# Expert output (y) phase: exchange of the weight low-half split and the activation low-half split between the Vector and GpSimd engines

A Trainium2 kernel in raw Bass, reviewed for correctness before it was run.

## The reference

~~~python
import math
import jax, jax.numpy as jnp
from jax import lax
import numpy as np
D_MODEL = 1024
BATCH = 1
SEQ = 512
DEPTH = 2
DEC_BATCH = 8
DEC_SEQ = 1
PAST_LEN = 2048
PAGE_SIZE = 128
N_MIXERS = 2
N_GMLP = (DEPTH + 1) // 2
N_ATT = DEPTH // 2
CHUNK = 128
GMLP_WIDTH = 2 * D_MODEL
GMLP_GROUPS = 8
GMLP_GROUP_DIM = GMLP_WIDTH // GMLP_GROUPS
N_HEADS = 16
HEAD_DIM = D_MODEL // N_HEADS
N_KV_HEADS = 4
GROUP = N_HEADS // N_KV_HEADS
IDX_HEADS = 8
IDX_DIM = 64
TOPK_MAX = 256
Q_BLOCK = 128
ROPE_THETA = 10000.0
IDX_SCALE = (IDX_DIM ** -0.5) * (IDX_HEADS ** -0.5)
ATT_SIZES = (N_HEADS * HEAD_DIM, N_KV_HEADS * HEAD_DIM, N_KV_HEADS * HEAD_DIM,
             IDX_HEADS * IDX_DIM, IDX_DIM, IDX_HEADS)
ATT_PROJ = sum(ATT_SIZES)
PEER_HEADS = 8
N_KEYS = 128
N_EXPERTS = N_KEYS * N_KEYS
PEER_TOPK = 16
PEER_KEY_DIM = 256
PEER_HALF = PEER_KEY_DIM // 2
PEER_BLOCK = 128
EPS = 1e-6
kernel_name = "gmlp_dsa_peer_hybrid_step"
def _rms(x, g):
    xf = x.astype(jnp.float32)
    y = xf * lax.rsqrt(jnp.mean(xf * xf, axis=-1, keepdims=True) + EPS)
    return (y * g.astype(jnp.float32)).astype(x.dtype)
def _rope(x, pos):
    half = x.shape[-1] // 2
    inv = jnp.exp(-math.log(ROPE_THETA) * jnp.arange(half, dtype=jnp.float32) / half)
    ang = pos.astype(jnp.float32)[:, None] * inv[None, :]
    cos = jnp.cos(ang)[:, None, :]
    sin = jnp.sin(ang)[:, None, :]
    xf = x.astype(jnp.float32)
    x1, x2 = xf[..., :half], xf[..., half:]
    return jnp.concatenate([x1 * cos - x2 * sin, x2 * cos + x1 * sin], axis=-1).astype(x.dtype)
def _gmlp_mix(h, w_in, v_g, w_s, b_s, w_out):
    B, T, _ = h.shape
    uv = h @ w_in
    u, v = uv[..., :GMLP_WIDTH], uv[..., GMLP_WIDTH:]
    v = _rms(v, v_g)
    n_chunks = -(-T // CHUNK)
    pad = n_chunks * CHUNK - T
    vp = jnp.pad(v, ((0, 0), (0, pad), (0, 0))).reshape(B, n_chunks, CHUNK, GMLP_GROUPS, GMLP_GROUP_DIM)
    causal = jnp.tril(jnp.ones((CHUNK, CHUNK), dtype=bool))
    ws = jnp.where(causal, w_s, 0)
    mixed = jnp.einsum('gts,bcsgd->bctgd', ws, vp) + b_s.T[None, None, :, :, None]
    mixed = mixed.reshape(B, n_chunks * CHUNK, GMLP_WIDTH)[:, :T]
    return (u * mixed) @ w_out, v
def _att_project(h, w_in, qn_g, kn_g, ikn_g, pos):
    B, T, _ = h.shape
    p = h @ w_in
    splits = [int(s) for s in np.cumsum(ATT_SIZES)[:-1]]
    q, k, v, qi, ki, wi = jnp.split(p, splits, axis=-1)
    q = _rope(_rms(q.reshape(B, T, N_HEADS, HEAD_DIM), qn_g), pos)
    k = _rope(_rms(k.reshape(B, T, N_KV_HEADS, HEAD_DIM), kn_g), pos)
    v = v.reshape(B, T, N_KV_HEADS, HEAD_DIM)
    qi = _rope(qi.reshape(B, T, IDX_HEADS, IDX_DIM), pos)
    ki = _rope(_rms(ki, ikn_g)[:, :, None, :], pos)[:, :, 0]
    return q, k, v, qi, ki, wi
def _sparse_attend(q, qi, wi, ki_all, q_pos, n_keep, gather_kv):
    B, Tq = q.shape[0], q.shape[1]
    s = jax.nn.relu(jnp.einsum('bthd,bsd->bths', qi, ki_all))
    score = jnp.einsum('bths,bth->bts', s, wi).astype(jnp.float32) * IDX_SCALE
    key_pos = jnp.arange(ki_all.shape[1])
    admissible = key_pos[None, :] <= q_pos[:, None]
    score = jnp.where(admissible[None], score, -jnp.inf)
    _, idx = lax.top_k(score, n_keep)
    sel_ok = idx <= q_pos[None, :, None]
    k_sel, v_sel = gather_kv(idx)
    qg = q.reshape(B, Tq, N_KV_HEADS, GROUP, HEAD_DIM)
    logits = jnp.einsum('bthgd,btnhd->bthgn', qg, k_sel).astype(jnp.float32) * (HEAD_DIM ** -0.5)
    logits = jnp.where(sel_ok[:, :, None, None, :], logits, -jnp.inf)
    prob = jax.nn.softmax(logits, axis=-1).astype(v_sel.dtype)
    o = jnp.einsum('bthgn,btnhd->bthgd', prob, v_sel)
    return o.reshape(B, Tq, N_HEADS * HEAD_DIM)
def _take_rows(a, idx):
    return jax.vmap(lambda ab, ib: ab[ib])(a, idx)
def _att_prompt(h, w_in, qn_g, kn_g, ikn_g, w_out):
    B, S, _ = h.shape
    pos = jnp.arange(S)
    q, k, v, qi, ki, wi = _att_project(h, w_in, qn_g, kn_g, ikn_g, pos)
    n_keep = min(TOPK_MAX, S // 4)
    nb = S // Q_BLOCK
    def gather(idx):
        return _take_rows(k, idx), _take_rows(v, idx)
    def blocks(a):
        return a.reshape((B, nb, Q_BLOCK) + a.shape[2:]).swapaxes(0, 1)
    def one_block(args):
        qb, qib, wib, posb = args
        return _sparse_attend(qb, qib, wib, ki, posb, n_keep, gather)
    o = lax.map(one_block, (blocks(q), blocks(qi), blocks(wi), pos.reshape(nb, Q_BLOCK)))
    o = o.swapaxes(0, 1).reshape(B, S, N_HEADS * HEAD_DIM)
    return o @ w_out, k, v, ki
def _att_sample(h, ck, cv, cik, page_table, w_in, qn_g, kn_g, ikn_g, w_out):
    B, T, _ = h.shape
    pos = PAST_LEN + jnp.arange(T)
    q, k, v, qi, ki, wi = _att_project(h, w_in, qn_g, kn_g, ikn_g, pos)
    n_pages = PAST_LEN // PAGE_SIZE
    ki_past = cik[page_table].reshape(B, n_pages * PAGE_SIZE, IDX_DIM)
    ki_all = jnp.concatenate([ki_past, ki], axis=1)
    n_keep = min(TOPK_MAX, (PAST_LEN + T) // 4)
    def gather(idx):
        is_new = (idx >= PAST_LEN)[..., None, None]
        past = jnp.minimum(idx, PAST_LEN - 1)
        phys = jnp.take_along_axis(page_table, (past // PAGE_SIZE).reshape(B, -1), axis=1).reshape(idx.shape)
        off = past % PAGE_SIZE
        new = jnp.clip(idx - PAST_LEN, 0, T - 1)
        k_sel = jnp.where(is_new, _take_rows(k, new), ck[phys, off])
        v_sel = jnp.where(is_new, _take_rows(v, new), cv[phys, off])
        return k_sel, v_sel
    o = _sparse_attend(q, qi, wi, ki_all, pos, n_keep, gather)
    return o @ w_out, k, v, ki
def _peer(h, w_q, sub_k1, sub_k2, expert_u, expert_v):
    shape = h.shape
    x = h.reshape(-1, D_MODEL)
    n = x.shape[0]
    nb = -(-n // PEER_BLOCK)
    xp = jnp.pad(x, ((0, nb * PEER_BLOCK - n), (0, 0))).reshape(nb, PEER_BLOCK, D_MODEL)
    def one_block(xb):
        q = (xb @ w_q).reshape(PEER_BLOCK, PEER_HEADS, 2, PEER_HALF)
        s1 = jnp.einsum('thd,kd->thk', q[:, :, 0], sub_k1).astype(jnp.float32)
        s2 = jnp.einsum('thd,kd->thk', q[:, :, 1], sub_k2).astype(jnp.float32)
        v1, i1 = lax.top_k(s1, PEER_TOPK)
        v2, i2 = lax.top_k(s2, PEER_TOPK)
        cand = (v1[..., :, None] + v2[..., None, :]).reshape(PEER_BLOCK, PEER_HEADS, PEER_TOPK * PEER_TOPK)
        cand_idx = (i1[..., :, None] * N_KEYS + i2[..., None, :]).reshape(PEER_BLOCK, PEER_HEADS, PEER_TOPK * PEER_TOPK)
        top_s, top_pos = lax.top_k(cand, PEER_TOPK)
        eidx = jnp.take_along_axis(cand_idx, top_pos, axis=-1)
        gate = jax.nn.softmax(top_s, axis=-1)
        u = expert_u[eidx]
        act = jax.nn.gelu(jnp.einsum('thkd,td->thk', u, xb))
        vv = expert_v[eidx]
        return jnp.einsum('thk,thkd->td', (gate * act).astype(vv.dtype), vv)
    y = lax.map(one_block, xp).reshape(-1, D_MODEL)[:n]
    return y.reshape(shape)
def setup_inputs(seed: int = 0) -> dict:
    key = jax.random.key(seed)
    ks = jax.random.split(key, 24)
    n_pages = PAST_LEN // PAGE_SIZE
    n_used = DEC_BATCH * n_pages
    n_pool = (5 * n_used + 3) // 4
    f32 = jnp.float32
    def nrm(k, shape, scale):
        return jax.random.normal(k, shape, f32) * scale
    def gain(k, shape):
        return 1.0 + 0.02 * jax.random.normal(k, shape, f32)
    page_table = jax.random.permutation(ks[0], n_pool)[:n_used].reshape(DEC_BATCH, n_pages).astype(jnp.int32)
    return {
        "x_prompt": nrm(ks[1], (BATCH, SEQ, D_MODEL), 1.0),
        "x_sample": nrm(ks[2], (DEC_BATCH, DEC_SEQ, D_MODEL), 1.0),
        "cache_k": nrm(ks[3], (N_ATT, n_pool, PAGE_SIZE, N_KV_HEADS, HEAD_DIM), 1.0),
        "cache_v": nrm(ks[4], (N_ATT, n_pool, PAGE_SIZE, N_KV_HEADS, HEAD_DIM), 1.0),
        "cache_idx_k": nrm(ks[5], (N_ATT, n_pool, PAGE_SIZE, IDX_DIM), 1.0),
        "page_table": page_table,
        "norm_mix_g": gain(ks[6], (DEPTH, D_MODEL)),
        "norm_ffn_g": gain(ks[7], (DEPTH, D_MODEL)),
        "gmlp_w_in": nrm(ks[8], (N_GMLP, D_MODEL, 2 * GMLP_WIDTH), D_MODEL ** -0.5),
        "gmlp_v_g": gain(ks[9], (N_GMLP, GMLP_WIDTH)),
        "gmlp_w_s": nrm(ks[10], (N_GMLP, GMLP_GROUPS, CHUNK, CHUNK), CHUNK ** -0.5),
        "gmlp_b_s": gain(ks[11], (N_GMLP, GMLP_GROUPS, CHUNK)),
        "gmlp_w_out": nrm(ks[12], (N_GMLP, GMLP_WIDTH, D_MODEL), 0.5 * GMLP_WIDTH ** -0.5),
        "att_w_in": nrm(ks[13], (N_ATT, D_MODEL, ATT_PROJ), D_MODEL ** -0.5),
        "att_q_norm_g": gain(ks[14], (N_ATT, HEAD_DIM)),
        "att_k_norm_g": gain(ks[15], (N_ATT, HEAD_DIM)),
        "att_idx_k_norm_g": gain(ks[16], (N_ATT, IDX_DIM)),
        "att_w_out": nrm(ks[17], (N_ATT, N_HEADS * HEAD_DIM, D_MODEL), (N_HEADS * HEAD_DIM) ** -0.5),
        "peer_w_q": nrm(ks[18], (DEPTH, D_MODEL, PEER_HEADS * PEER_KEY_DIM), D_MODEL ** -0.5),
        "peer_sub_k1": nrm(ks[19], (DEPTH, N_KEYS, PEER_HALF), PEER_HALF ** -0.5),
        "peer_sub_k2": nrm(ks[20], (DEPTH, N_KEYS, PEER_HALF), PEER_HALF ** -0.5),
        "peer_u": nrm(ks[21], (DEPTH, N_EXPERTS, D_MODEL), D_MODEL ** -0.5),
        "peer_v": nrm(ks[22], (DEPTH, N_EXPERTS, D_MODEL), 0.1),
    }
def reference(x_prompt, x_sample, cache_k, cache_v, cache_idx_k, page_table,
              norm_mix_g, norm_ffn_g,
              gmlp_w_in, gmlp_v_g, gmlp_w_s, gmlp_b_s, gmlp_w_out,
              att_w_in, att_q_norm_g, att_k_norm_g, att_idx_k_norm_g, att_w_out,
              peer_w_q, peer_sub_k1, peer_sub_k2, peer_u, peer_v):
    xp, xs = x_prompt, x_sample
    kp_l, vp_l, ip_l, ks_l, vs_l, is_l, cv_l = [], [], [], [], [], [], []
    for layer in range(DEPTH):
        a = layer // N_MIXERS
        hp = _rms(xp, norm_mix_g[layer])
        hs = _rms(xs, norm_mix_g[layer])
        if layer % N_MIXERS == 0:
            op, _ = _gmlp_mix(hp, gmlp_w_in[a], gmlp_v_g[a], gmlp_w_s[a], gmlp_b_s[a], gmlp_w_out[a])
            os_, v_rows = _gmlp_mix(hs, gmlp_w_in[a], gmlp_v_g[a], gmlp_w_s[a], gmlp_b_s[a], gmlp_w_out[a])
            cv_l.append(v_rows)
        else:
            op, kp, vp, ip = _att_prompt(hp, att_w_in[a], att_q_norm_g[a], att_k_norm_g[a],
                                         att_idx_k_norm_g[a], att_w_out[a])
            os_, ksm, vsm, ism = _att_sample(hs, cache_k[a], cache_v[a], cache_idx_k[a], page_table,
                                             att_w_in[a], att_q_norm_g[a], att_k_norm_g[a],
                                             att_idx_k_norm_g[a], att_w_out[a])
            kp_l.append(kp); vp_l.append(vp); ip_l.append(ip)
            ks_l.append(ksm); vs_l.append(vsm); is_l.append(ism)
        xp = xp + op
        xs = xs + os_
        xp = xp + _peer(_rms(xp, norm_ffn_g[layer]), peer_w_q[layer], peer_sub_k1[layer],
                        peer_sub_k2[layer], peer_u[layer], peer_v[layer])
        xs = xs + _peer(_rms(xs, norm_ffn_g[layer]), peer_w_q[layer], peer_sub_k1[layer],
                        peer_sub_k2[layer], peer_u[layer], peer_v[layer])
    new_k_prompt = jnp.stack(kp_l)
    new_v_prompt = jnp.stack(vp_l)
    new_idx_k_prompt = jnp.stack(ip_l)
    new_k_sample = jnp.stack(ks_l)
    new_v_sample = jnp.stack(vs_l)
    new_idx_k_sample = jnp.stack(is_l)
    new_chunk_v_sample = jnp.stack(cv_l)
    return (xp, xs, new_k_prompt, new_v_prompt, new_idx_k_prompt,
            new_k_sample, new_v_sample, new_idx_k_sample, new_chunk_v_sample)
_drawn_inputs = setup_inputs
def setup_inputs(seed=0):
    import zlib
    import numpy as np
    out = dict(_drawn_inputs(seed))
    spreads = {}
    factors = {'norm_ffn_g': 4.304,
     'gmlp_v_g': 2.776,
     'gmlp_b_s': 3.549,
     'att_q_norm_g': 8.0,
     'att_k_norm_g': 2.892}
    for name, (base, spread) in spreads.items():
        noise = np.random.default_rng([zlib.crc32(name.encode()), seed]).standard_normal(out[name].shape)
        drawn = base * np.exp(spread * noise) if base else spread * noise
        out[name] = __import__('jax').numpy.asarray(drawn.astype(out[name].dtype))
    for name, factor in factors.items():
        out[name] = (out[name] * factor).astype(out[name].dtype)
    return out
~~~

## The kernel before

This version passed the check below.

Parts that the change does not touch are left out, as marked.

~~~python
import math
from contextlib import ExitStack
import numpy as np
import concourse.bass as bass
from concourse import mybir
F32 = mybir.dt.float32
F32R = mybir.dt.float32r
BF16 = mybir.dt.bfloat16
U32 = mybir.dt.uint32
I32 = mybir.dt.int32
ALU = mybir.AluOpType
ACT = mybir.ActivationFunctionType
AX = mybir.AxisListType.X
P = 128
D = 1024
KC = D // P
TP, TS = 512, 8
T = TP + TS
HT = T // 2
NB = 5
BLOCK = [(b * P, P) for b in range(4)] + [(TP, TS)]
EPS = 1e-6
WIDTH = 2 * D
VT = WIDTH // P
GROUPS = 8
NHEAD, NKV, HD, IH = 16, 4, 64, 8
PH, NK, TOPK = 8, 128, 16
HTN = 2 * PH
SLOTS = PH * TOPK
TG = 16
ND = 448
NSG = (TP - ND) // TG
NG = ND // TG
NDB = TP // P
SR = PH * TS
RB = 4
GRP = 8
LOW = -3.0e38
PHASES = [("v_in", VT), ("u_in", VT), ("w_out", VT), ("q0", HTN), ("s0", NK), ("y0", NK),
          ("att", 20), ("ao", 8), ("q1", HTN), ("s1", NK), ("y1", NK)]
BASE = {}
N_SLABS = 0
# ... lines 43 to 45 left out
LEN = dict(PHASES)
DVE_TILES = {}
# ... lines 48 to 51 left out
MIX_AFTER = [[]] * 4 + [[0], [1], [2], [3], [4], [5], [6, 7], [8], [9, 10], [11, 12], [13], [14, 15]]
ACT_TILES = {"s0": 0, "s1": NK}
# ... lines 54 to 59 left out
OUTS = {"yT": (P, KC, T), "chunk_v": (TS, WIDTH), "kT": (HD, NKV, T), "vT": (P, 2, T), "kiT": (HD, T)}
TILES = [("ki", 0), ("wi", 0)] + [("qi", j) for j in range(4)] + [("k", j) for j in range(NKV)] + [
    ("q", j) for j in range(8)] + [("v", j) for j in range(2)]
NORMED = {"ki": 2, "k": 1, "q": 0}
ROPED = {"ki", "k", "q", "qi"}
PAST, PAGES, NPOOL = 2048, 16, 160
SK = PAST + 1
UNIT = 4
NU = PAGES // UNIT
UK = UNIT * P
IDX_SCALE = (HD ** -0.5) * (IH ** -0.5)
KEEP_P, KEEP_S = 128, 256
LANES = P // TS
ITEMS = 4 * NHEAD
DIGITS = 32 // 4 + 3
STEPS = NU * TS
OUT = -1.0e30
def build(nc, a, outs, layers=2):
    LAST_L = layers - 1
    stop_slab = N_SLABS if layers == 2 else BASE["att"]
    es = ExitStack()
    with es:
        def sem(name):
            return es.enter_context(nc.semaphore(name))
        START = 16512
# ... lines 85 to 180 left out
        HG = TG // 2
# ... lines 182 to 287 left out
        acc = es.enter_context(nc.psum_tensor("acc", [P, 2, 2, 512], F32))
        misc = es.enter_context(nc.psum_tensor("misc", [P, 4, 512], F32))
        act_d = [nc.dram_tensor(f"act_d{l}", [NK, P, ND], F32).ap() for l in range(2)]
        gate_d = [nc.dram_tensor(f"gate_d{l}", [NG, P, NK, TG], F32).ap() for l in range(2)]
        route_d = [nc.dram_tensor(f"route_d{l}", [NSG, TG, 3, PH, TOPK], F32).ap() for l in range(2)]
# ... lines 293 to 353 left out
        TAIL = 2 * TOPK - 8
        Y_FIRST = 2 * TOPK - TAIL
        STEPS_OF = [min(P, ND - b * P) // HG for b in range(NDB)]
        N_CONST = 10
        N_ATT = 13
        @block.sync
        def _(sp):
            def load(n, r):
                sp.dma_start(raw[r][:], a["slabs"][n].rearrange("p (c m) -> p c m", c=KC)).then_inc(
                    raw_loaded[r], 16)
            sp.dma_start(x[:], a["xT"]).then_inc(x_loaded, 16)
            for r in range(4):
                load(r, r)
            def next_load(q, r):
                sp.wait_ge(hi_done, q * 4 + (r - 3))
                sp.wait_ge(lo_done, q * 4 + (r - 3))
                load(q * 4 + r, r)
            def loads(first, last):
# ... lines 372 to 374 left out
            def peer_loads(l, last):
# ... lines 376 to 378 left out
                def step(q, r):
                    next_load(q + (q0 + 1), r)
                    n = q * 4 + r
                    sp.wait_ge(acc_free_act, n + (l * NK + 3))
                    sp.dma_start(act_d[l][n], gelu[:, r % 2, :]).then_inc(act_stored[r % 2], 16)
                def steps(count):
# ... lines 385 to 436 left out
        def _(pe):
            def slab(n, r, par, m_hi, m_lo, start=True, stop=True, free=None, made=None):
                pe.wait_ge(hi_done, n + 1)
                pe.wait_ge(lo_done, n + 1)
                if free is not None:
                    pe.wait_ge(*free)
                for c in range(KC):
                    if made is not None:
                        made(c)
                    for w, m in ((w_hi[r], m_hi), (w_hi[r], m_lo), (w_lo[r], m_hi)):
                        for half in range(2):
                            last = pe.matmul(acc[:, par, half, 0:HT], w[:, c, :],
                                             m(c)[:, half * HT:(half + 1) * HT],
                                             start=start and c == 0 and w is w_hi[r] and m is m_hi,
                                             stop=stop and c == KC - 1 and w is w_lo[r])
                last.then_inc(slab_done, 1)
            def dense(n, r, par, m_hi, m_lo, free, made=None):
                pe.wait_ge(hi_done, n + 1)
                pe.wait_ge(lo_done, n + 1)
                pe.wait_ge(*free)
                for c in range(KC):
                    for w, m in ((w_hi[r], m_hi), (w_hi[r], m_lo), (w_lo[r], m_hi)):
                        last = pe.matmul(acc[:, 0, par, 0:ND], w[:, c, :], m(c)[:, 0:ND],
                                         start=c == 0 and w is w_hi[r] and m is m_hi,
                                         stop=c == KC - 1 and w is w_lo[r])
                last.then_inc(slab_done, 1)
            def norm(k):
                for c in range(KC):
# ... lines 465 to 516 left out
            def out_steps(m, first=False):
                for par in range(2):
                    for kh in range(2):
                        slab(m * 2 + (BASE["w_out"] + 2 * par + kh), kh, par,
                             lambda c: g_hi[:, kh * KC + c, :], lambda c: g_lo[:, kh * KC + c, :],
                             start=kh == 0, stop=kh == 1,
                             free=(acc_free_dve, m + (DVE_TILES["w_out"] + par + 1)) if kh == 0 else None,
                             made=(lambda c: pe.wait_ge(g_lo_done, kh * KC + c + 1)) if first and par == 0 else None)
            out_steps(0, True)
            with pe.Fori(2, 8, 2) as m:
# ... lines 527 to 536 left out
            def peer(l):
# ... lines 538 to 566 left out
                for b, (t0, w) in enumerate(BLOCK[:NDB]):
                    B = l * NDB + b
# ... lines 569 to 619 left out
                def y_group(j, par):
                    for c in range(GRP):
                        m_hi = lambda k: y_hi[par][:, k, :]
                        m_lo = lambda k: y_lo[par][:, k, :]
                        if c == 0:
                            pe.wait_ge(y_lo_done, j * GRP + (W0 + GRP))
                        dense(j * GRP + (base + c), c % 2, c % 2, m_hi, m_lo,
                              free=(acc_free_dve, j * GRP + (DVE_TILES[f"y{l}"] + c + 1)))
# ... lines 628 to 806 left out
            norm(1)
            linear("q0", 1)
            peer(0)
            if layers == 2:
# ... lines 811 to 817 left out
        def _(act):
# ... lines 819 to 822 left out
            def split(q, r, first=False):
                act.wait_ge(raw_loaded[r], q * 16 + 16)
                if not first:
                    act.wait_ge(slab_done, q * 4 + (r - 1))
                act.activation(w_hi[r % 2][:], raw[r][:], ACT.Copy).then_inc(hi_done, 1)
            def ahead(q, r, last=False):
                if not last:
                    split(q + 1 if r == 3 else q, (r + 1) % 4)
# ... lines 831 to 857 left out
            def v_steps(q, first):
                for r in range(4):
                    ahead(q, r)
                    if not (first and r == 0):
                        m = q * 4 + (r - 1)
                        par = (r + 1) % 2
# ... lines 864 to 887 left out
            for f in range(VT):
                n = BASE["u_in"] + f
                ahead(n // 4, n % 4)
            for f in range(VT):
                if f == 0:
                    act.wait_ge(vnorm_done, NB)
                    act.dma_start(outs["chunk_v"], vtok[0:TS, 4, :]).then_inc(vout, 16)
                    act.wait_ge(slab_done, BASE["w_out"])
                act.wait_ge(g_done, f + 1)
                act.activation(g_hi[:, f, :], u[:, f, :], ACT.Copy).then_inc(g_hi_done, 1)
            def plain(phase, last=False):
                q0 = BASE[phase] // 4
                with act.Fori(q0, q0 + LEN[phase] // 4, 1) as q:
                    for r in range(4):
                        ahead(q, r)
            plain("w_out")
            norm(1, lambda c: (acc_free_dve, DVE_TILES["w_out"] + c + 3))
            plain("q0")
            def peer(l):
                q0 = BASE[f"s{l}"] // 4
                B0 = BASE[f"s{l}"]
                done = [0]
                H0 = l * 2 * NG
                def s_step(q, r):
                    ahead(q + q0, r)
                    n = q * 4 + r
                    par = r % 2
                    act.wait_ge(slab_done, n + (B0 + 1))
                    act.wait_ge(act_stored[par], (q * 2 + (l * NK // 2 + r // 2 + 1)) * 16)
                    act.activation(gelu[:, par, :], acc[:, 0, par, 0:ND], ACT.Gelu_apprx_tanh).then_inc(acc_free_act, 1)
                def s_only(count):
                    with act.Fori(done[0] // 4, (done[0] + count) // 4, 1) as q:
# ... lines 920 to 929 left out
                J = NK // GRP
                W0 = l * NK
                def load_group(j, par):
                    act.dma_start(abuf[par][:], act_d[l][bass.ds(j * GRP, GRP)].rearrange("i p t -> p i t")).then_inc(
                        group_loaded[par], 16)
                    act.dma_start(gbuf[par][:], gate_d[l][:, :, bass.ds(j * GRP, GRP), :].rearrange(
                        "n p i t -> p n i t")).then_inc(group_loaded[par], 16)
                def load_first():
                    for par in range(2):
                        act.wait_ge(act_stored[par], (l * NK // 2 + 2 * GRP // 2 + 1) * 16)
                        act.wait_ge(gate_stored[par], ((l + 1) * NG // 2 + 1) * 16)
                    load_group(0, 0)
                    load_group(1, 1)
                def hi_part(j, c, par):
                    act.wait_ge(y_mult, j * GRP + (W0 + c + 1))
                    act.activation(y_hi[par][:, c, 0:ND], abuf[par][:, c, :], ACT.Copy).then_inc(y_hi_done, 1)
                act.wait_ge(s_sc_done, l + 1)
                act.activation(scS[0:SR], acc[0:SR, 0, 1, 0:2 * P].rearrange("p (s i) -> p s i", s=2),
                               ACT.Copy).then_inc(s_sc_taken, 1)
                for b, (t0, w) in enumerate(BLOCK[:NDB]):
                    B = l * NDB + b
# ... lines 951 to 968 left out
                    act.wait_ge(routeT_done, B + 1)
                    wd = min(w, ND - t0)
                    act.activation(idxT[:, :, t0:t0 + wd],
                                   misc[:, 2, 0:2 * P].rearrange("p (k t) -> p k t", k=2)[:, :, 0:wd],
# ... lines 973 to 998 left out
                group_act(0)
                s_only(NK - 4 - done[0])
                q = done[0] // 4
                for r in range(4):
# ... lines 1003 to 1006 left out
                for j in range(J):
                    par = j % 2
                    if j + 2 < J:
                        act.wait_ge(y_lo_done, W0 + (j + 1) * GRP)
                        load_group(j + 2, par)
                    for c in range(GRP):
                        n = j * GRP + c
                        ahead(yq0 + n // 4, n % 4, last=l == LAST_L and n == NK - 1)
                        if j + 1 < J:
                            if c == 0:
                                act.wait_ge(slab_done, j * GRP + BASE[f"y{l}"])
                            hi_part(j + 1, c, 1 - par)
                        if n % 32 == Y_FIRST % 32 + TOPK and n // 32 < NSG - 1:
                            group_act(n // 32 + 1)
                        if n % 32 == Y_FIRST % 32 + 1 and n // 32 < NSG:
                            group_out(n // 32)
            def attention():
                base = BASE["att"]
                q0 = base // 4
                n_norm = [0]
                def after(s):
# ... lines 1028 to 1042 left out
                for s in range(20):
                    ahead(q0 + s // 4, s % 4)
                    if TILES[s][0] in NORMED:
                        act.wait_ge(traw_done, sum(k in ROPED for k, _ in TILES[:s]) + 1)
# ... lines 1047 to 1057 left out
                def take_products(u, n):
# ... lines 1059 to 1066 left out
                    act.activation(logits[:, u * UK:u * UK + n], misc[:, 2 + (u % 2), 0:n], ACT.Copy).then_inc(
                        s_log_taken, 1)
                act.wait_ge(slab_done, base + 20)
                act.dma_start(behind[:], a["behind"].partition_broadcast(P)).then_inc(behind_loaded, 16)
                for k in range(STEPS):
# ... lines 1072 to 1078 left out
                    if k % TS == TS - 1:
                        act.wait_ge(unit_used, 4 + k + 1)
                        take_products(k // TS, UK)
                    if k % 2 == 0 and 2 <= k and k + 3 < STEPS:
                        load_unit(k + 3)
                act.wait_ge(s_new_done, 1)
# ... lines 1085 to 1117 left out
                for i in range(ITEMS + 4):
                    if i >= NHEAD + 3 and (i - 3) % NHEAD == 0:
                        b = (i - 3) // NHEAD - 1
                        for k in range(2):
# ... lines 1122 to 1155 left out
        def _(dve):
# ... lines 1157 to 1161 left out
            def norm(k):
# ... lines 1163 to 1168 left out
                for c in range(0, KC, 2):
# ... lines 1170 to 1173 left out
                    dve.tensor_tensor(h_lo[:, c, :], sq[:, c, :], h_hi[:, c, :].bitcast(F32),
                                      ALU.subtract).then_inc(h_lo_even, 1)
            def halves(t):
                return t.rearrange("p (h t) -> p h t", h=2)
# ... lines 1178 to 1184 left out
            def v_steps(n, first):
                for r in range(4):
                    dve.wait_ge(slab_done, n + r + 1)
                    if not first or r >= 2:
                        dve.wait_ge(vtr_done, n + r - 1)
                    dve.tensor_copy(halves(vT[:, r % 2, :]), acc[:, r % 2, :, 0:HT]).then_inc(acc_free_dve, 1)
# ... lines 1191 to 1216 left out
            for f in range(VT):
                n = BASE["u_in"] + f
                dve.wait_ge(slab_done, n + 1)
                dve.tensor_copy(halves(u[:, f, :]), acc[:, n % 2, :, 0:HT]).then_inc(acc_free_dve, 1)
                dve.wait_ge(acc_free_dve, DVE_TILES["u_in"] + f + 3)
                for g in MIX_AFTER[f]:
                    mixed(g)
            for f in range(VT):
                dve.wait_ge(g_hi_done, f + 1)
                dve.tensor_tensor(g_lo[:, f, :], u[:, f, :], g_hi[:, f, :].bitcast(F32), ALU.subtract).then_inc(
                    g_lo_done, 1)
            for m in range(8):
                dve.wait_ge(slab_done, BASE["w_out"] + 2 * m + 2)
                dve.tensor_tensor(halves(x[:, m, :]), halves(x[:, m, :]), acc[:, m % 2, :, 0:HT], ALU.add).then_inc(
                    acc_free_dve, 1)
            norm(1)
            def q_tiles(l):
                with dve.Fori(0, HTN // 2, 1) as i:
                    for r in range(2):
                        dve.wait_ge(slab_done, i * 2 + (BASE[f"q{l}"] + r + 1))
                        dve.tensor_copy(halves(qT[:, bass.ds(i * 2 + r, 1), :].squeeze(1)),
                                        acc[:, r, :, 0:HT]).then_inc(acc_free_dve, 1)
# ... lines 1239 to 1252 left out
            def chosen(w, heads, values, scratch, kv, ki, kf, sums, sums2, tv, tp, td, rw, rwf, pick, out, exp_in):
# ... lines 1254 to 1263 left out
                dve.tensor_tensor(td[0:w], tv[0:w], tv[0:w, :, 0:1].to_broadcast([w, heads, TOPK]),
                                  ALU.subtract).then_inc(exp_in, 1)
                dve.tensor_scalar(rw[0:w, 0], tp[0:w], 4, None, ALU.logical_shift_right).then_inc(dve_step, step.up())
                dve.tensor_scalar(rw[0:w, 1], tp[0:w], 15, None, ALU.bitwise_and).then_inc(dve_step, step.up())
# ... lines 1268 to 1291 left out
            def routing(l, b):
                t0, w = BLOCK[b]
                B = l * NDB + b
# ... lines 1295 to 1301 left out
            def sample_routing(l):
                dve.wait_ge(s_sc_taken, l + 1)
                chosen(SR, 1, scS, workS, keyvS, keyiS, keyfS, candS, cworkS, topvS, toppS, topdS, rowS, rowfS, hotS,
                       routeS, s_gate_in)
                dve.scalar_tensor_tensor(expert[0:SR], routeS[0:SR, 0, 0], float(NK), routeS[0:SR, 1, 0], ALU.mult,
                                         ALU.add).then_inc(expert_done, 1)
            def sample_dot(l, k):
# ... lines 1309 to 1357 left out
            def group_add(l, g):
                dve.wait_ge(p_y_done, l * NSG + g + 1)
                t0 = ND + g * TG
                dve.tensor_tensor(x[:, :, t0:t0 + TG], x[:, :, t0:t0 + TG],
                                  misc[:, 2, 0:KC * TG].rearrange("p (c t) -> p c t", c=KC), ALU.add).then_inc(
# ... lines 1363 to 1372 left out
            def peer(l):
# ... lines 1374 to 1386 left out
                for b, (t0, w) in enumerate(BLOCK[:NDB]):
                    B = l * NDB + b
# ... lines 1389 to 1400 left out
                        dve.wait_ge(h_rows_taken, l + 1)
                        dve.tensor_copy(count_row, iota[:]).then_inc(dve_step, step.up())
                        dve.wait_ge(dve_step, step.at)
                    dve.wait_ge(slotT_done, B + 1)
                    if b == 3:
                        dve.wait_ge(s_y_done, l + 1)
                        dve.tensor_tensor(x[:, :, TP:T], x[:, :, TP:T],
                                          acc[:, 1, 0, 0:KC * TS].rearrange("p (c t) -> p c t", c=KC),
                                          ALU.add).then_inc(s_y_added, 1)
                        dve.tensor_tensor(h_sp[:], h_hi[:, :, ND:TP].bitcast(F32), h_lo[:, :, ND:TP].bitcast(F32),
                                          ALU.add).then_inc(dve_step, step.up())
                        dve.wait_ge(dve_step, step.at)
                        group_rows(l, 0)
                    for r in range(STEPS_OF[b]):
                        half = H0 + t0 // HG + r
                        one_hots(half, t0 + r * HG, r % 2, half < 2)
                        if b == 1:
                            sample_dot(l, r)
                        if b == 2:
                            sample_value(l, r)
                        if b == 3 and r == 3:
                            dve.wait_ge(p_route_loaded, 16 * NSG * PH * (l + 1))
                            dve.scalar_tensor_tensor(expertP[:], routeP[:, :, 0], float(NK), routeP[:, :, 1], ALU.mult,
                                                     ALU.add).then_inc(p_expert_done, 1)
                    if b == 1:
                        dve.wait_ge(rows_used, l * 2 * TOPK + TOPK)
                        dve.sem_inc(dots_done, 1)
                    if b == 2:
                        dve.wait_ge(rows_used, (l + 1) * 2 * TOPK)
                        dve.sem_inc(v_sum_done, 1)
                W0 = l * NK
                J = NK // GRP
                GL0 = l * (J // 2)
                def weigh(j, c):
                    par = j % 2
                    if c == 0:
                        dve.wait_ge(group_loaded[par], 32 * (GL0 + j // 2 + 1))
                    dve.tensor_tensor(abuf[par][:, c, :].rearrange("p (n t) -> p n t", t=TG),
                                      abuf[par][:, c, :].rearrange("p (n t) -> p n t", t=TG),
                                      gbuf[par][:, :, c, :], ALU.mult).then_inc(y_mult, 1)
                def low_part(j, c):
                    par = j % 2
                    dve.wait_ge(y_hi_done, W0 + j * GRP + c + 1)
                    dve.tensor_tensor(y_lo[par][:, c, 0:ND], abuf[par][:, c, :], y_hi[par][:, c, 0:ND].bitcast(F32),
                                      ALU.subtract).then_inc(y_lo_done, 1)
                def sparse(i):
                    g, k = divmod(i, 2 * TOPK)
                    if k < TOPK:
                        group_dot(l, g, k)
                    else:
                        group_value(l, g, k - TOPK)
                    if k == TOPK and g + 1 < NSG:
                        group_rows(l, g + 1)
                for i in range(TOPK):
                    sparse(i)
                for c in range(GRP):
                    weigh(0, c)
                for c in range(GRP):
                    sparse(TOPK + c)
                    low_part(0, c)
                for n in range(NK):
                    j, c = divmod(n, GRP)
                    if j + 1 < J:
                        if c == 0:
                            weigh(j + 1, 0)
                        if c + 1 < GRP:
                            weigh(j + 1, c + 1)
                    if TAIL + n < NSG * 2 * TOPK:
                        sparse(TAIL + n)
                    if j + 1 < J:
                        low_part(j + 1, c)
                    if n % 32 == 18 and n // 32 < NSG:
                        group_add(l, n // 32)
                    dve.wait_ge(slab_done, BASE[f"y{l}"] + n + 1)
                    dve.wait_ge(acc_free_dve, DVE_TILES[f"y{l}"] + n + 2 - GRP + 1)
                    dve.tensor_tensor(x[:, c, 0:ND], x[:, c, 0:ND], acc[:, 0, c % 2, 0:ND],
                                      ALU.add).then_inc(acc_free_dve, 1)
            def attention():
                base = BASE["att"]
                n_norm, n_rot = [0], [0]
                dve.wait_ge(att_loaded, 16 * N_ATT)
                dve.wait_ge(h_lo_even, 3 * KC // 2)
                dve.wait_ge(h_lo_odd, 3 * KC // 2)
                dve.memset(qiM[:], 0.0).then_inc(dve_step, step.up())
                dve.memset(qM[:], 0.0).then_inc(dve_step, step.up())
                dve.wait_ge(dve_step, step.at)
                dve.sem_inc(sel_ready, 1)
                def after(s):
                    kind, j = TILES[s]
                    par = s % 2
                    if kind not in ROPED:
                        return
                    if kind in NORMED:
                        dve.wait_ge(hs_done, n_norm[0] + 1)
                        dve.tensor_scalar(halves(ms_h[:]), misc[:, 0:2, 0:HT], 1.0 / HD, EPS, ALU.mult,
                                          ALU.add).then_inc(hs_taken, 1)
                    n = n_rot[0]
                    dve.wait_ge(rot_done, n + 1)
                    dve.tensor_tensor(halves(rb[:]), acc[:, par, :, 0:HT], halves(sinT[:]), ALU.mult).then_inc(
                        acc_free_dve, 1)
                    dve.wait_ge(acc_free_dve, DVE_TILES["att"] + s + 3)
                    dve.wait_ge(ra_done, n + 1)
                    if kind in NORMED:
                        dve.tensor_tensor(ra[n % 2][:], ra[n % 2][:], rb[:], ALU.add).then_inc(ra_used, 1)
                        dve.wait_ge(rms_h_done, n_norm[0] + 1)
                        r = rms_h[n_norm[0] % 2]
                        dve.reciprocal(r[:], r[:]).then_inc(rrms_done, 1)
                        n_norm[0] += 1
                    else:
                        dve.tensor_tensor(dest[kind](j), ra[n % 2][:], rb[:], ALU.add).then_inc(ra_used, 1)
                        dve.wait_ge(ra_used, n + 1)
                        dve.sem_inc(rope_done, 1)
                    dve.wait_ge(ra_used, n + 1)
                    n_rot[0] += 1
                for s in range(20):
                    kind, j = TILES[s]
                    par = s % 2
                    dve.wait_ge(slab_done, base + s + 1)
                    src = acc[:, par, :, 0:HT]
                    if kind in NORMED:
# ... lines 1521 to 1660 left out
                def output(i):
                    b, h = divmod(i, NHEAD)
                    dve.wait_ge(exp_done, i + 1)
                    if b and h == 0:
                        dve.wait_ge(oT_done, 2 * b)
                    dve.reciprocal(rinv[:, i:i + 1], psums[:, i:i + 1]).then_inc(dve_step, step.up())
# ... lines 1667 to 1670 left out
                for i in range(ITEMS + 4):
                    if i >= NHEAD + 3 and (i - 3) % NHEAD == 0:
                        b = (i - 3) // NHEAD - 1
                        for k in range(2):
                            dve.wait_ge(oT_hi, 2 * b + k + 1)
                            part = h_hi[:, 4 * k:4 * k + 4, b * P:(b + 1) * P]
                            dve.tensor_tensor(h_lo[:, 4 * k:4 * k + 4, b * P:(b + 1) * P],
                                              acc[:, 1, k, :].rearrange("p (k t) -> p k t", t=P), part.bitcast(F32),
                                              ALU.subtract).then_inc(oT_lo, 1)
                    if i < ITEMS:
                        biased(i)
                    if 3 <= i < ITEMS + 3:
                        output(i - 3)
                dve.wait_ge(oS_done, 1)
                dve.tensor_tensor(h_lo[:, :, TP:T], oS[:], h_hi[:, :, TP:T].bitcast(F32), ALU.subtract).then_inc(
                    oS_done, 1)
                for m in range(8):
                    dve.wait_ge(slab_done, BASE["ao"] + m + 1)
                    dve.tensor_tensor(halves(x[:, m, :]), halves(x[:, m, :]), acc[:, m % 2, :, 0:HT], ALU.add).then_inc(
                        acc_free_dve, 1)
# ... lines 1691 to 1700 left out
        def _(pool):
            def split(q, r, first=False):
                pool.wait_ge(hi_done, q * 4 + (r + 1))
                if not first:
                    pool.wait_ge(slab_done, q * 4 + (r - 1))
                pool.tensor_tensor(w_lo[r % 2][:], raw[r][:], w_hi[r % 2][:].bitcast(F32), ALU.subtract).then_inc(
                    lo_done, 1)
            def ahead(q, r, last=False):
                if not last:
                    split(q + 1 if r == 3 else q, (r + 1) % 4)
            def plain(q0, count):
                with pool.Fori(q0, q0 + count, 1) as q:
                    for r in range(4):
                        ahead(q, r)
            def norm(k):
                for c in range(1, KC, 2):
                    pool.wait_ge(h_hi_done, k * KC + c + 1)
                    pool.tensor_tensor(h_lo[:, c, :], sq[:, c, :], h_hi[:, c, :].bitcast(F32),
                                       ALU.subtract).then_inc(h_lo_odd, 1)
            split(0, 0, first=True)
            norm(0)
            for r in range(4):
                ahead(0, r)
            plain(1, BASE["q0"] // 4 - 1)
            norm(1)
            plain(BASE["q0"] // 4, HTN // 4)
            def peer(l):
                q0 = BASE[f"s{l}"] // 4
                done = 0
                def fetch(of, l, k, j):
                    if j >= 2:
                        pool.wait_ge(rows_used, j - 1)
                    pool.indirect_dma_start(out=rows[k % 2][0:SR, :], out_offset=None, in_=a[f"{of}{l}"],
                                            in_offset=bass.IndirectOffsetOnAxis(ap=expert[0:SR, k:k + 1], axis=0)).then_inc(
                        rows_loaded[k % 2], 16)
                for b in range(NDB):
                    if b not in (1, 2):
                        plain(q0 + done // 4, 3 + STEPS_OF[b] // 4)
                        done += 12 + STEPS_OF[b]
                        continue
                    j0 = l * 2 * TOPK + (TOPK if b == 2 else 0)
                    of = "u" if b == 1 else "v"
                    plain(q0 + done // 4, 2)
                    if b == 1:
                        pool.wait_ge(expert_done, l + 1)
                    fetch(of, l, 0, j0)
                    fetch(of, l, 1, j0 + 1)
                    done += 8
                    plain(q0 + done // 4, 1)
                    done += 4
                    for r in range(P // HG):
                        ahead(q0 + (done + r) // 4, r % 4)
                        if r < TOPK - 2:
                            fetch(of, l, r + 2, j0 + r + 2)
                    done += P // HG
                def group_fetch(i):
                    g, k = divmod(i, 2 * TOPK)
                    n = l * NSG * 2 * TOPK + i
                    if n >= RB:
                        pool.wait_ge(p_rows_used, n - RB + 1)
                    of = "u" if k < TOPK else "v"
                    pool.indirect_dma_start(out=rows_p[n % RB][:], out_offset=None, in_=a[f"{of}{l}"],
                                            in_offset=bass.IndirectOffsetOnAxis(
                                                ap=expertP[:, g, k % TOPK:k % TOPK + 1], axis=0)).then_inc(
                        p_rows_loaded[n % RB], 16)
                fetched = 0
                for n in range(done, 2 * NK):
                    ahead(q0 + n // 4, n % 4, last=l == LAST_L and n == 2 * NK - 1)
                    if n == done:
                        pool.wait_ge(p_expert_done, l + 1)
                        for par in range(2):
                            pool.wait_ge(gate_stored[par], ((l + 1) * NG // 2 + 1) * 16)
                    while fetched < min(n - done + 3, NSG * 2 * TOPK):
                        group_fetch(fetched)
                        fetched += 1
            peer(0)
            if layers == 2:
                pool.wait_ge(acc_free_dve, DVE_TILES["att"] + 2)
                for dst, src in ((cosT, "cos"), (sinT, "sin"), (rot, "rot"), (headones, "headones"), (again, "again"),
                                 (cbias, "cbias"), (sel8, "sel8"), (e64, "e64"), (e8, "e8"), (lanes, "lanes"),
                                 (lane_step, "lane_step"), (lane_sum, "lane_sum"),
                                 (table, "table")):
                    pool.dma_start(dst[:], a[src]).then_inc(att_loaded, 16)
                norm(2)
                n_ra, n_rms = [0], [0]
                normed = {}
                def scale(s):
                    if s in normed:
                        n, m = normed[s]
                        kind, j = TILES[s]
                        pool.wait_ge(ra_used, n + 1)
                        pool.wait_ge(rrms_done, m + 1)
                        pool.tensor_tensor(dest[kind](j), ra[n % 2][:], rms_h[m % 2][:], ALU.mult).then_inc(rrms_used, 1)
                        pool.wait_ge(rrms_used, m + 1)
                        pool.sem_inc(rope_done, 1)
                for s in range(20):
                    ahead(BASE["att"] // 4 + s // 4, s % 4)
                    scale(s - 2)
                    kind, j = TILES[s]
                    if kind in ROPED:
                        n = n_ra[0]
                        pool.wait_ge(traw_done, n + 1)
                        if n >= 2:
                            pool.wait_ge(ra_used, n - 1)
                        pool.tensor_tensor(ra[n % 2][:], traw[s % 2][:], cosT[:], ALU.mult).then_inc(ra_done, 1)
                        if kind in NORMED:
                            normed[s] = n, n_rms[0]
                            n_rms[0] += 1
                        n_ra[0] += 1
                scale(18)
                scale(19)
                plain(BASE["ao"] // 4, 2)
                norm(3)
                plain(BASE["q1"] // 4, HTN // 4)
                peer(1)
                pool.wait_ge(kv_out, 48)
            pool.wait_ge(acc_free_dve, DVE_TILES[f"y{LAST_L}"] + NK + 2)
            pool.dma_start(outs["yT"], x[:]).then_inc(stored, 16)
            pool.wait_ge(stored, 16)
            pool.wait_ge(vout, 16)
def _slabs(w):
    n = w.shape[1] // P
# ... lines 1823 to 1829 left out
def rotary():
# ... lines 1831 to 1838 left out
    return np.tile(np.cos(ang), (4, 1)).astype(f), np.tile(np.sin(ang), (4, 1)).astype(f), swap
def layout(i, layers=2):
# ... lines 1841 to 1844 left out
    for l in range(layers):
        if l == 1:
            slabs += att_slabs(i)
        slabs.append(_slabs(np.asarray(i["peer_w_q"])[l]))
        slabs.append(np.asarray(i["peer_u"])[l].reshape(P, NK, KC, P).transpose(1, 3, 2, 0).reshape(NK, P, D))
        slabs.append(np.asarray(i["peer_v"])[l].reshape(P, NK // GRP, GRP, KC, P).transpose(1, 3, 0, 2, 4).reshape(
            NK, P, D))
    xs = np.concatenate([np.asarray(i["x_prompt"])[0], np.asarray(i["x_sample"])[:, 0]], 0)
    ws = np.asarray(i["gmlp_w_s"])[0]
# ... lines 1854 to 1856 left out
    arrays = {
# ... lines 1858 to 1870 left out
        "sel_t": np.tile(np.eye(TS, dtype=f), (PH, 1)),
        "sel_p": np.tile(np.eye(TG, dtype=f), (PH, 1)),
# ... lines 1873 to 1876 left out
    if layers == 2:
        cos, sin, swap = rotary()
        g = np.stack([np.tile(np.asarray(i[n])[0], 2) for n in ("att_q_norm_g", "att_k_norm_g", "att_idx_k_norm_g")], 1)
# ... lines 1880 to 1889 left out
        arrays |= {
# ... lines 1891 to 1894 left out
            "sel8": np.tile(np.eye(IH, dtype=f), (1, TS)),
# ... lines 1896 to 1905 left out
def kernel(**inputs):
# ... lines 1907 to 1910 left out
    a = {n: nc.dram_tensor(f"{n}_in", v.shape, mybir.dt.from_np(v.dtype), kind="ExternalInput").ap()
         for n, v in arrays.items()}
    outs = {n: nc.dram_tensor(f"{n}_out", s, F32, kind="ExternalOutput").ap() for n, s in OUTS.items()}
# ... lines 1914 to 1922 left out
~~~

## The change

In the y phase, two subtractions of similar form are exchanged between engines. The Vector engine now computes `w_lo` for the value slabs just ahead of the TensorE (`weight_low`). GpSimd now computes `y_lo` for groups 1 to 15 (`low_part`), next to its row fetches. The counts of `lo_done` and `y_lo_done` keep their meaning, so the TensorE, ScalarE and load queue waits stay as they were. GpSimd still splits the first slab of the y phase and the first slab of the phase that follows.

~~~diff
--- before.py
+++ after.py
@@ -1442,8 +1442,15 @@
                     par = j % 2
                     dve.wait_ge(y_hi_done, W0 + j * GRP + c + 1)
                     dve.tensor_tensor(y_lo[par][:, c, 0:ND], abuf[par][:, c, :], y_hi[par][:, c, 0:ND].bitcast(F32),
                                       ALU.subtract).then_inc(y_lo_done, 1)
+                def weight_low(n):
+                    r = n % 4
+                    dve.wait_ge(hi_done, n + 1)
+                    dve.wait_ge(slab_done, n - 1)
+                    dve.wait_ge(lo_done, n)
+                    dve.tensor_tensor(w_lo[r % 2][:], raw[r][:], w_hi[r % 2][:].bitcast(F32), ALU.subtract).then_inc(
+                        lo_done, 1)
                 def sparse(i):
                     g, k = divmod(i, 2 * TOPK)
                     if k < TOPK:
                         group_dot(l, g, k)
@@ -1464,12 +1471,12 @@
                         if c == 0:
                             weigh(j + 1, 0)
                         if c + 1 < GRP:
                             weigh(j + 1, c + 1)
+                    if n < NK - 1:
+                        weight_low(BASE[f"y{l}"] + n + 1)
                     if TAIL + n < NSG * 2 * TOPK:
                         sparse(TAIL + n)
-                    if j + 1 < J:
-                        low_part(j + 1, c)
                     if n % 32 == 18 and n // 32 < NSG:
                         group_add(l, n // 32)
                     dve.wait_ge(slab_done, BASE[f"y{l}"] + n + 1)
                     dve.wait_ge(acc_free_dve, DVE_TILES[f"y{l}"] + n + 2 - GRP + 1)
@@ -1763,17 +1770,25 @@
                                             in_offset=bass.IndirectOffsetOnAxis(
                                                 ap=expertP[:, g, k % TOPK:k % TOPK + 1], axis=0)).then_inc(
                         p_rows_loaded[n % RB], 16)
                 fetched = 0
+                def low_part(j, c):
+                    par = j % 2
+                    pool.wait_ge(y_hi_done, l * NK + j * GRP + c + 1)
+                    pool.tensor_tensor(y_lo[par][:, c, 0:ND], abuf[par][:, c, :], y_hi[par][:, c, 0:ND].bitcast(F32),
+                                       ALU.subtract).then_inc(y_lo_done, 1)
                 for n in range(done, 2 * NK):
-                    ahead(q0 + n // 4, n % 4, last=l == LAST_L and n == 2 * NK - 1)
+                    if n < NK or n == 2 * NK - 1:
+                        ahead(q0 + n // 4, n % 4, last=l == LAST_L and n == 2 * NK - 1)
                     if n == done:
                         pool.wait_ge(p_expert_done, l + 1)
                         for par in range(2):
                             pool.wait_ge(gate_stored[par], ((l + 1) * NG // 2 + 1) * 16)
                     while fetched < min(n - done + 3, NSG * 2 * TOPK):
                         group_fetch(fetched)
                         fetched += 1
+                    if NK <= n < 2 * NK - GRP:
+                        low_part((n - NK) // GRP + 1, n % GRP)
             peer(0)
             if layers == 2:
                 pool.wait_ge(acc_free_dve, DVE_TILES["att"] + 2)
                 for dst, src in ((cosT, "cos"), (sinT, "sin"), (rot, "rot"), (headones, "headones"), (again, "again"),
~~~

## The check

The check is the build for the chip, then a run in the instruction-level simulator with its race detector on. The run must end, and the outputs must be finite and agree with the reference within bounds. The ways it can end:

A. it passes
B. a data race: two accesses to the same memory (SBUF, PSUM or DRAM) that nothing orders, a PSUM bank conflict among them
C. a semaphore race: a wait that different increments can meet, or an increment or clear that is not ordered with a wait and can change what the wait sees
D. deadlock or hang: instructions wait on each other for ever, whether the build finds the cycle, the simulator stops, or the run times out
E. NaN or inf turns up in an output or on the way
F. wrong values: finite, but they differ from the reference by more than the check allows
G. a read of memory that was never written or still holds another tile's data, or an access out of bounds
H. the build refuses the kernel: no space, an operand or instruction that the hardware rules do not allow, or a check of the builder such as low-precision accumulation
I. the chip stops the program with an error

## The review, before the run

**Index arithmetic of the split.** Every phase length is a multiple of 4, so absolute slab n lives in `raw[n % 4]` and `w_lo[n % 2]`. `weight_low(n)` uses the same indices. It waits `hi_done >= n + 1` and `slab_done >= n - 1`, exactly as the GpSimd `split` does.

GpSimd covers slab BASE[y] (loop n = 127). DVE covers BASE[y]+1 to BASE[y]+127. GpSimd takes BASE[y]+128 at loop n = 255, unless it is the last layer. Each slab is split once, so the totals agree.

**`lo_done`, GpSimd to DVE.** The first `weight_low` waits `dve.wait_ge(lo_done, n)` with n = BASE[y]+1. The DVE increment therefore follows GpSimd's. Safe.

**`lo_done`, DVE to GpSimd (layer 0).** Let m = BASE["att"] = BASE["y0"]+128.
- The last DVE split is slab m-1, in DVE iteration 126. Its increment should take `lo_done` from m-1 to m.
- GpSimd then runs `ahead` at n = 255, which splits slab m. It waits `hi_done >= m+1` and `slab_done >= m-1` and increments `lo_done`. It has no wait on `lo_done`.
- `slab_done >= m-1` says slab m-2 has finished, and that slab needed only `lo_done >= m-1`, the DVE split of iteration 125.
- `hi_done >= m+1` comes from ScalarE's split of slab m. That waits for the same `slab_done >= m-1` and for `raw_loaded`. The load behind it asks only `lo_done >= m-3`.
- ScalarE's last eight trips have no `hi_part`, `load_group` or `group_out`, so they add no link to DVE. GpSimd's last `low_part` is at n = 247, and its link to DVE reaches back only to `weigh(15, 7)` in DVE iteration 118.

Nothing orders DVE's increment for slab m-1 before GpSimd's increment for slab m. The TensorE wait for slab m-1, `pe.wait_ge(lo_done, n + 1)`, asks for m. One increment from either engine meets it. If GpSimd's came first, the TensorE would read `w_lo[1]` before DVE had written it.

The load queue's reuse of `raw[3]` waits for the same count. In likely timing DVE is earlier, since it can start once it has added slab m-3. The values would probably be right, but the order is not enforced. Layer 1 skips this split through `last`.

**`y_lo_done`.** DVE makes group 0 (8 counts) and GpSimd makes the other 120. GpSimd's first `low_part(1, 0)` waits `y_hi_done`. That follows ScalarE's `hi_part`, which follows `y_mult` from `weigh(1, 0)`, issued by DVE after `low_part(0, 7)`. DVE completes in order, so the handoff is ordered. The return to DVE in layer 1 is ordered through the slabs.

**`y_lo`, `y_hi`, `abuf`.** ScalarE rewrites `y_hi` of a parity only after the slabs of the group two before are done. GpSimd's write of `y_lo` follows `y_hi_done`, so it inherits that order. `load_group` waits `y_lo_done` before it overwrites `abuf`, so GpSimd's reads are finished. Safe.

**Deadlock.**
- DVE iteration k needs ScalarE's `ahead` of iteration k, which needs slab k-1.
- Slab k-1 needs the DVE split of iteration k-2.
- `weight_low` stands before `sparse` and before the wait for slab k, so DVE does not hold up slab k+1.
- GpSimd's fetch 26+k needs rows used through `sparse(22 + k)`, DVE iteration k-2.
- Its `low_part` at step k needs `weigh` from DVE iteration k-1, or the start of iteration k when c is 0.

No cycle found.

**Build rules and numerics.** Both engines already ran subtractions of this form with the same dtypes. All operands are in SBUF, so GpSimd does not touch PSUM. The arithmetic is unchanged, and no index leaves its tile.

**Least trusted place.** `if n < NK or n == 2 * NK - 1: ahead(...)` on GpSimd in layer 0: a second producer of `lo_done` that does not wait for the first producer's last increment. `pool.wait_ge(lo_done, m)` before that split would close it.

Chances: A 0.13, B 0.07, C 0.72, D 0.04, E 0.01, F 0.01, G 0.01, H 0.01, I 0.00.

Forecast: C

## The result

The version failed with a semaphore race.

~~~text
SemaphoreRace: Pool (I-33564) increments semaphore 105:lo_done from 320 to 321 and is not ordered after SP (I-35217)'s wait for it >= 320, which can be met by DVE (I-27676) (incremented it to 320) and also by this update: on hardware the wait may pass after either.
~~~

## The repair

A later version passed the same check. Against the failing version:

~~~diff
--- before.py
+++ after.py
@@ -1772,18 +1772,20 @@
                         p_rows_loaded[n % RB], 16)
                 fetched = 0
                 def low_part(j, c):
                     par = j % 2
                     pool.wait_ge(y_hi_done, l * NK + j * GRP + c + 1)
                     pool.tensor_tensor(y_lo[par][:, c, 0:ND], abuf[par][:, c, :], y_hi[par][:, c, 0:ND].bitcast(F32),
                                        ALU.subtract).then_inc(y_lo_done, 1)
                 for n in range(done, 2 * NK):
                     if n < NK or n == 2 * NK - 1:
+                        if n >= NK and l < LAST_L:
+                            pool.wait_ge(lo_done, BASE[f"y{l}"] + NK)
                         ahead(q0 + n // 4, n % 4, last=l == LAST_L and n == 2 * NK - 1)
                     if n == done:
                         pool.wait_ge(p_expert_done, l + 1)
                         for par in range(2):
                             pool.wait_ge(gate_stored[par], ((l + 1) * NG // 2 + 1) * 16)
                     while fetched < min(n - done + 3, NSG * 2 * TOPK):
                         group_fetch(fetched)
                         fetched += 1
                     if NK <= n < 2 * NK - GRP:
~~~

## Why

**The cause.** Before the change GpSimd made every `lo_done` increment, in its own program order, so a count named one set of finished splits. The change gives DVE slabs BASE["y0"]+1 to BASE["y0"]+127 through `weight_low`. GpSimd takes over again at loop index 255:

`if n < NK or n == 2 * NK - 1:` followed by `ahead(q0 + n // 4, n % 4, ...)`.

That handover back to GpSimd has no ordering on `lo_done`.

**Numbers.** The phase lengths before "att" are 16+16+16+16+128+128 = 320, so y0 starts at 192 and "att" at 320. The lines that compute `BASE` are left out, but the tool's 320 agrees.

- DVE iteration 126 calls `weight_low(319)`. It waits `hi_done` 320, `slab_done` 318 and `lo_done` 319, and takes `lo_done` from 319 to 320.
- GpSimd at n = 255 has q0 = 16, so `ahead(79, 3)` calls `split(80, 0)`, slab 320. It waits `hi_done` 321 and `slab_done` 319, then increments `lo_done`.
- `slab_done` 319 means slab 318 is finished, and of `lo_done` that needed only 319; its wait on `acc_free_dve` asks for DVE's add of slab 316, which comes two iterations before `weight_low(319)`. ScalarE's split of slab 320 waits for the same `slab_done` and for its load. That load needed `lo_done` 317.

None of these depends on DVE's split of slab 319. DVE's increment and GpSimd's are unordered, and whichever lands first brings the count to 320.

**The message.** SP's `sp.wait_ge(lo_done, q * 4 + (r - 3))` asks for 320 when q = 80 and r = 3. That is the load of slab 323 into `raw[3]`, which slab 319 still occupies until DVE has read it. The wait should mean "DVE has split slab 319", but GpSimd's increment can also meet it. In the simulated run DVE came first ("incremented it to 320") and GpSimd went "from 320 to 321".

**The repair.** `pool.wait_ge(lo_done, BASE[f"y{l}"] + NK)` waits for 320 in layer 0. When GpSimd's split is still to come, only DVE's split of slab 319 can complete that count. GpSimd's increment now follows DVE's, so a count of 320 or more implies that slab 319 is split. This is a real ordering and cures the fault; the run that passed shows the check satisfied.

The condition `n >= NK`, inside the outer `if`, selects only n = 255. `l < LAST_L` leaves out the last layer, where `last` skips the split and there is no increment to order. For n below 128 the wait is neither wanted nor made. The wait adds no cycle: GpSimd's 128 fetches and its last `low_part` (n = 247) come earlier in its program.

**Lines with no part in it.** The move of `low_part` to GpSimd and the two producers of `y_lo_done` are kept unchanged in the later version that passed. The first handover, GpSimd to DVE, was already ordered by `dve.wait_ge(lo_done, n)`.

**Not settled.** TensorE's `pe.wait_ge(lo_done, n + 1)` for slab 319 also asks for 320 and stands in the same position by the code. The tool printed only SP's wait. No run shows the bad order or wrong values.

## On a chip

It could do harm: if GpSimd's increment landed first, TensorE could use `w_lo[1]` before DVE had written slab 319's low half, or SP could reload `raw[3]` while DVE still had to read it. By the code DVE may start about one slab sooner, so the bad order is unlikely but not excluded. This rests on the code and on the Trainium skill's big-picture page, which says that engines run in parallel and synchronise only through semaphores; no chip run is shown.

## The review in hindsight

The review was right, in letter and in place. The step that decided it was asking what GpSimd's split of slab m truly waits for, and following each answer back: "`slab_done >= m-1` says slab m-2 has finished, and that slab needed only `lo_done >= m-1`". It then checked the path through ScalarE and the load, and found `lo_done >= m-3`. With its notes on ScalarE's last eight trips and GpSimd's last `low_part`, that covered the routes it named by which DVE's last increment might have been implied. It did not spell out slab 318's wait on `acc_free_dve`, which reaches back to an earlier DVE iteration and changes nothing.

It also checked the opposite handover separately and found it ordered, so it did not treat the two ends as alike. It rightly set aside layer 1 because of `last`, and the wait it proposed, `pool.wait_ge(lo_done, m)`, is the one the repair adds.

One small difference: it put TensorE's wait first and mentioned the load queue only in passing, while the tool named SP's wait. Both ask for the same count, so the diagnosis does not change.

## What to carry to other kernels

When part of a counting sequence moves to another engine and more increments can land than some wait asks for, check both ends of the moved range: where a wait can be met by either the old producer's last increment or the new producer's first without the other, the new producer's first must be ordered after the old producer's last one. Equal totals are not enough: where more increments can land than a wait asks for, its count does not say which items are done unless the order of the increments is fixed. To test a handover, follow the second producer's waits back, earlier ones in its program included, and see whether any of them needs the first producer's last increment. If none does, the handover is unordered. A wait on the shared semaphore at the exact count is one way to order it; check that nothing but the first producer's last increment can complete that count and that the wait closes no cycle.
